# Halved weight split for input units 1 and 3, a two-part load of the first constant table, and later placement of three output-product steps

A Trainium2 kernel in raw Bass, reviewed for correctness before it was run.

## The reference

~~~python
import jax, jax.numpy as jnp
from jax import lax
import numpy as np
D_MODEL = 1024
BATCH = 1
SEQ = 512
DEPTH = 1
DEC_BATCH = 8
DEC_SEQ = 4
PAST_LEN = 4096
PAGE_SIZE = 128
RET_HEADS = 4
RET_DK = 128
RET_DV = 128
GLA_HEADS = 4
GLA_DK = 64
GLA_DV = 128
GLA_GATE_RANK = 16
GLA_GATE_TAU = 16.0
D_FF = 2816
CONV_WIDTH = 3
CHUNK = 64
ROPE_BASE = 10000.0
EPS = 1e-6
SPLIT_SIZES = (RET_HEADS * RET_DK, RET_HEADS * RET_DK, RET_HEADS * RET_DV, RET_HEADS * RET_DV,
               GLA_HEADS * GLA_DK, GLA_HEADS * GLA_DK, GLA_HEADS * GLA_DV, GLA_HEADS * GLA_DV,
               GLA_GATE_RANK, D_MODEL, D_MODEL)
D_IN = (2 * RET_HEADS * RET_DK + 2 * RET_HEADS * RET_DV + 2 * GLA_HEADS * GLA_DK
        + 2 * GLA_HEADS * GLA_DV + GLA_GATE_RANK + 2 * D_MODEL)
kernel_name = 'hybrid_retention_gla_convffn_step'
def rmsnorm(x, g):
    xf = x.astype(jnp.float32)
    y = xf * lax.rsqrt(jnp.mean(xf * xf, axis=-1, keepdims=True) + EPS)
    return (y * g.astype(jnp.float32)).astype(x.dtype)
def group_rmsnorm(o, g):
    B, L, H, dv = o.shape
    of = o.astype(jnp.float32)
    y = of * lax.rsqrt(jnp.mean(of * of, axis=-1, keepdims=True) + EPS)
    y = y.reshape(B, L, H * dv) * g.astype(jnp.float32)
    return y.astype(o.dtype)
def rotary(t, pos):
    half = t.shape[-1] // 2
    inv = ROPE_BASE ** (-jnp.arange(half, dtype=jnp.float32) / half)
    ang = pos[:, None] * inv[None, :]
    cos = jnp.cos(ang)[None, :, None, :]
    sin = jnp.sin(ang)[None, :, None, :]
    tf = t.astype(jnp.float32)
    t1, t2 = tf[..., :half], tf[..., half:]
    out = jnp.concatenate([t1 * cos - t2 * sin, t1 * sin + t2 * cos], axis=-1)
    return out.astype(t.dtype)
def chunked_gated_linear(q, k, v, log_a, s0):
    B, L, H, dk = q.shape
    dv = v.shape[-1]
    C = CHUNK if L % CHUNK == 0 else L
    n = L // C
    def to_chunks(t):
        return t.astype(jnp.float32).reshape(B, n, C, H, t.shape[-1]).transpose(1, 0, 3, 2, 4)
    qc, kc, vc, ac = to_chunks(q), to_chunks(k), to_chunks(v), to_chunks(log_a)
    mask = jnp.tril(jnp.ones((C, C), dtype=bool))
    def step(S, inp):
        qi, ki, vi, ai = inp
        b = jnp.cumsum(ai, axis=2)
        b_last = b[:, :, -1:, :]
        q_dec = qi * jnp.exp(b)
        k_dec = ki * jnp.exp(-b)
        scores = jnp.einsum('bhid,bhjd->bhij', q_dec, k_dec)
        scores = jnp.where(mask, scores, 0.0)
        o = (jnp.einsum('bhij,bhjv->bhiv', scores, vi)
             + jnp.einsum('bhid,bhdv->bhiv', q_dec, S))
        k_tail = ki * jnp.exp(b_last - b)
        S_new = (jnp.exp(b_last[:, :, 0, :])[..., None] * S
                 + jnp.einsum('bhjd,bhjv->bhdv', k_tail, vi))
        return S_new, o
    S, o = lax.scan(step, s0.astype(jnp.float32), (qc, kc, vc, ac))
    o = o.transpose(1, 0, 3, 2, 4).reshape(B, L, H, dv)
    return o.astype(v.dtype), S.astype(s0.dtype)
def causal_dwconv(u, prev, w, b):
    L = u.shape[1]
    ext = jnp.concatenate([prev.astype(u.dtype), u], axis=1)
    out = b + ext[:, 0:L] * w[0]
    for i in range(1, CONV_WIDTH):
        out = out + ext[:, i:i + L] * w[i]
    return out, ext[:, -(CONV_WIDTH - 1):]
def split_cols(p):
    outs, start = [], 0
    for s in SPLIT_SIZES:
        outs.append(p[..., start:start + s])
        start += s
    return outs
def layer(x, pos, s_ret, s_gla, conv_prev, ln1, w_in, w_gate_up, b_gate_up, g_ret, g_gla,
          w_ret_out, w_gla_out, w_o, ln2, w_up, conv_w, conv_b, w_down):
    B, L, _ = x.shape
    n = rmsnorm(x, ln1)
    proj = n @ w_in
    rq, rk, rv, rg, gq, gk, gv, gg, ga, m_r, m_g = split_cols(proj)
    rq = rotary(rq.reshape(B, L, RET_HEADS, RET_DK), pos)
    rk = rotary(rk.reshape(B, L, RET_HEADS, RET_DK), pos) * (RET_DK ** -0.5)
    rv = rv.reshape(B, L, RET_HEADS, RET_DV)
    log_gamma = jnp.log(1.0 - 2.0 ** (-5.0 - jnp.arange(RET_HEADS, dtype=jnp.float32)))
    log_g = jnp.broadcast_to(log_gamma[None, None, :, None], (B, L, RET_HEADS, RET_DK))
    o_r, s_ret_new = chunked_gated_linear(rq, rk, rv, log_g, s_ret)
    y_r = (group_rmsnorm(o_r, g_ret) * jax.nn.silu(rg)) @ w_ret_out
    z = (ga @ w_gate_up + b_gate_up).astype(jnp.float32)
    log_a = (jax.nn.log_sigmoid(z) / GLA_GATE_TAU).reshape(B, L, GLA_HEADS, GLA_DK)
    gq = gq.reshape(B, L, GLA_HEADS, GLA_DK) * (GLA_DK ** -0.5)
    gk = gk.reshape(B, L, GLA_HEADS, GLA_DK)
    gv = gv.reshape(B, L, GLA_HEADS, GLA_DV)
    o_g, s_gla_new = chunked_gated_linear(gq, gk, gv, log_a, s_gla)
    y_g = (group_rmsnorm(o_g, g_gla) * jax.nn.silu(gg)) @ w_gla_out
    mix = jax.nn.sigmoid(m_r) * y_r + jax.nn.sigmoid(m_g) * y_g
    h = x + mix @ w_o
    n2 = rmsnorm(h, ln2)
    up = n2 @ w_up
    u, vv = up[..., :D_FF], up[..., D_FF:]
    uc, conv_tail = causal_dwconv(u, conv_prev, conv_w, conv_b)
    h = h + (jax.nn.gelu(uc, approximate=False) * vv) @ w_down
    return h, s_ret_new, s_gla_new, conv_tail
def setup_inputs(seed: int = 0) -> dict:
    key = jax.random.key(seed)
    ks = jax.random.split(key, 24)
    f32 = jnp.float32
    def nrm(k, shape, scale):
        return jax.random.normal(k, shape, f32) * scale
    def gain(k, shape):
        return 1.0 + 0.02 * jax.random.normal(k, shape, f32)
    return {
        'x_prompt': nrm(ks[0], (BATCH, SEQ, D_MODEL), 1.0),
        'x_sample': nrm(ks[1], (DEC_BATCH, DEC_SEQ, D_MODEL), 1.0),
        'state_ret': nrm(ks[2], (DEPTH, DEC_BATCH, RET_HEADS, RET_DK, RET_DV), 0.3),
        'state_gla': nrm(ks[3], (DEPTH, DEC_BATCH, GLA_HEADS, GLA_DK, GLA_DV), 0.3),
        'cache_conv': nrm(ks[4], (DEPTH, DEC_BATCH, CONV_WIDTH - 1, D_FF), 1.0),
        'ln1': gain(ks[5], (DEPTH, D_MODEL)),
        'w_in': nrm(ks[6], (DEPTH, D_MODEL, D_IN), D_MODEL ** -0.5),
        'w_gate_up': nrm(ks[7], (DEPTH, GLA_GATE_RANK, GLA_HEADS * GLA_DK), GLA_GATE_RANK ** -0.5),
        'b_gate_up': nrm(ks[8], (DEPTH, GLA_HEADS * GLA_DK), 0.1),
        'g_ret': gain(ks[9], (DEPTH, RET_HEADS * RET_DV)),
        'g_gla': gain(ks[10], (DEPTH, GLA_HEADS * GLA_DV)),
        'w_ret_out': nrm(ks[11], (DEPTH, RET_HEADS * RET_DV, D_MODEL), (RET_HEADS * RET_DV) ** -0.5),
        'w_gla_out': nrm(ks[12], (DEPTH, GLA_HEADS * GLA_DV, D_MODEL), (GLA_HEADS * GLA_DV) ** -0.5),
        'w_o': nrm(ks[13], (DEPTH, D_MODEL, D_MODEL), D_MODEL ** -0.5),
        'ln2': gain(ks[14], (DEPTH, D_MODEL)),
        'w_up': nrm(ks[15], (DEPTH, D_MODEL, 2 * D_FF), D_MODEL ** -0.5),
        'conv_w': nrm(ks[16], (DEPTH, CONV_WIDTH, D_FF), CONV_WIDTH ** -0.5),
        'conv_b': nrm(ks[17], (DEPTH, D_FF), 0.02),
        'w_down': nrm(ks[18], (DEPTH, D_FF, D_MODEL), D_FF ** -0.5),
        'ln_f': gain(ks[19], (D_MODEL,)),
    }
def reference(x_prompt, x_sample, state_ret, state_gla, cache_conv, ln1, w_in, w_gate_up,
              b_gate_up, g_ret, g_gla, w_ret_out, w_gla_out, w_o, ln2, w_up, conv_w, conv_b,
              w_down, ln_f):
    Bp, Lp, _ = x_prompt.shape
    Ls = x_sample.shape[1]
    dt = x_prompt.dtype
    pos_p = jnp.arange(Lp, dtype=jnp.float32)
    pos_s = PAST_LEN + jnp.arange(Ls, dtype=jnp.float32)
    hp, hs = x_prompt, x_sample
    rp, rs, gp, gs, cp, cs = [], [], [], [], [], []
    for l in range(DEPTH):
        wl = (ln1[l], w_in[l], w_gate_up[l], b_gate_up[l], g_ret[l], g_gla[l], w_ret_out[l],
              w_gla_out[l], w_o[l], ln2[l], w_up[l], conv_w[l], conv_b[l], w_down[l])
        zr = jnp.zeros((Bp, RET_HEADS, RET_DK, RET_DV), dt)
        zg = jnp.zeros((Bp, GLA_HEADS, GLA_DK, GLA_DV), dt)
        zc = jnp.zeros((Bp, CONV_WIDTH - 1, D_FF), dt)
        hp, sr_p, sg_p, cv_p = layer(hp, pos_p, zr, zg, zc, *wl)
        hs, sr_s, sg_s, cv_s = layer(hs, pos_s, state_ret[l], state_gla[l], cache_conv[l], *wl)
        rp.append(sr_p); rs.append(sr_s)
        gp.append(sg_p); gs.append(sg_s)
        cp.append(cv_p); cs.append(cv_s)
    y_prompt = rmsnorm(hp, ln_f)
    y_sample = rmsnorm(hs, ln_f)
    return (y_prompt, y_sample, jnp.stack(rp), jnp.stack(rs), jnp.stack(gp), jnp.stack(gs),
            jnp.stack(cp), jnp.stack(cs))
_drawn_inputs = setup_inputs
def setup_inputs(seed=0):
    import zlib
    import numpy as np
    out = dict(_drawn_inputs(seed))
    spreads = {}
    factors = {'g_ret': 8.0, 'g_gla': 8.0, 'ln2': 2.74, 'conv_b': 5.473, 'ln_f': 2.84}
    for name, (base, spread) in spreads.items():
        noise = np.random.default_rng([zlib.crc32(name.encode()), seed]).standard_normal(out[name].shape)
        drawn = base * np.exp(spread * noise) if base else spread * noise
        out[name] = __import__('jax').numpy.asarray(drawn.astype(out[name].dtype))
    for name, factor in factors.items():
        out[name] = (out[name] * factor).astype(out[name].dtype)
    return out
~~~

## The kernel before

This version passed the check below.

Parts that the change does not touch are left out, as marked.

~~~python
from contextlib import ExitStack
import numpy as np
import concourse.bass as bass
from concourse import mybir
F32 = mybir.dt.float32
F32R = mybir.dt.float32r
U32 = mybir.dt.uint32
ALU = mybir.AluOpType
ACT = mybir.ActivationFunctionType
P = 128
D_MODEL, SEQ, DEC_BATCH, DEC_SEQ, PAST_LEN = 1024, 512, 8, 4, 4096
HEADS, RET_DK, DV, GLA_DK, RANK = 4, 128, 128, 64, 16
D_FF, CONV_WIDTH, CHUNK, EPS = 2816, 3, 64, 1e-6
NS = DEC_BATCH * DEC_SEQ
NT = SEQ + NS
HALF = NT // 2
NJ = SEQ // P
NC = SEQ // CHUNK
KD = D_MODEL // P
KF = D_FF // P
UC = 256
EXT = 2 + SEQ + DEC_BATCH * (DEC_SEQ + 2)
CONV = EXT - 2
RQ, RK, RV, RG, GQ, GK, GV, GG, GA, MR = 0, 512, 1024, 1536, 2048, 2304, 2560, 3072, 3584, 3600
MG = MR + D_MODEL
HEAD_UNITS = [("gq", GQ), ("gk", GK), ("ga", GA), ("gv", GV), ("gv", GV + UC), ("rq", RQ), ("rq", RQ + UC),
              ("rk", RK), ("rk", RK + UC), ("rv", RV), ("rv", RV + UC), ("gg", GG), ("gg", GG + UC),
              ("rg", RG), ("rg", RG + UC)]
U_GA = 2
U_GATE = len(HEAD_UNITS)
GATES = [("gate", 0, 0), ("gate", 1, 0), ("out", None, 0)]
for _q in range(1, 4):
    GATES += [("four", 0, _q), ("three", 0, _q), ("four", 1, _q), ("three", 1, _q), ("out", None, _q)]
U_BLOCK = U_GATE + 3
U_WO = U_GATE + len(GATES)
U_UP = U_WO + 4
UPS = []
for _i in range(KF // 2):
    UPS += [("u", _i)] + ([("four", _i), ("three", _i)] if 1 <= _i <= 8 else [("v", _i)])
U_DOWN = U_UP + len(UPS)
UP_BLOCKS = range(1, 9)
KH = KF // 2
MD = 4
RING = 5
PARTS = 7 * MD
V_LN1, V_LN2, V_LNF, V_GRET, V_GGLA, V_CW, V_CB = 0, 8, 16, 24, 28, 32, 32 + 3 * KF
NV = V_CB + KF
C1_ID, C1_ONE, C1_EPS, C1_N = 0, 128, 256, 264
C2_DS, C2_QD, C2_TL, C2_TLS, C2_BM, C2_U, C2_U4, C2_PICK, C2_N = 0, 128, 256, 260, 264, 272, 400, 432, 464
def constants():
    f = np.float32
    c1 = np.zeros((P, C1_N), f)
    c1[:, C1_ID:C1_ID + P] = np.eye(P)
    c1[:, C1_ONE:C1_ONE + P] = 1.0
    c1[:, C1_EPS] = EPS
    c2 = np.zeros((P, C2_N), np.float64)
# ... lines 57 to 71 left out
    c2[:3 * NS, C2_BM:C2_BM + DEC_BATCH] = np.tile(s[:, None] // DEC_SEQ == np.arange(DEC_BATCH)[None, :], (3, 1))
# ... lines 73 to 96 left out
    return {n: k for k, n in enumerate(names)}
PSUM_STEPS = ("rstd1", "vec", "cache", "v", "z", "zs", "b", "kt", "gs", "gt", "gu", "gx", "go", "gw", "gn", "rk", "rs", "ro", "rw", "rp", "rn")
def middle_order():
    after = {
        (1, 0): [("vec",)], (1, 1): [("cache",)], (2, 1): [("sc",)], (3, 0): [("z",)], (3, 1): [("v", 0)],
        (4, 0): [("v", 1)], (4, 1): [("b", 0), ("v", 2), ("ex", 0), ("ws", 0), ("ws", 1)],
        (5, 0): [("v", 3)], (5, 1): [("kt", 0), ("ws", 2), ("gs", 0), ("rope", 0)],
        (6, 0): [("gu", 0), ("gt", 0), ("rope", 1)], (6, 1): [("go", 0), ("rope", 2)],
        (7, 0): [("b", 1), ("rope", 3)], (7, 1): [("ex", 1), ("rope", 4)],
        (8, 0): [("kt", 1), ("ws", 3), ("gs", 1), ("rope", 5)], (8, 1): [("gu", 1), ("gt", 1), ("rope", 6)],
        (9, 0): [("go", 1), ("rope", 7)], (9, 1): [("v", 4), ("gsq", 0)],
        (10, 0): [("ws", 4), ("v", 5), ("gn", 0), ("gsq", 1)],
        (10, 1): [("gn", 1), ("v", 6), ("gsq", 2)],
        (11, 1): [("rx", 0), ("rw", 0)],
        (12, 0): [("gn", 3), ("rsq", 0)],
        (12, 1): [("ro", 1), ("sl", 0), ("sl", 1), ("sl", 2), ("y1", 0), ("y1", 1)],
        (13, 0): [("rs", 2), ("rp", 2), ("ri", 0), ("y1", 2)],
        (13, 1): [("ro", 2), ("sl", 3), ("sl", 4), ("sl", 5), ("y1", 3), ("y2", 1)],
        (14, 0): [("y2", 2), ("y2", 3), ("y1", 4)],
        (14, 1): [("rn", 3), ("sl", 6), ("sl", 7), ("ri", 3), ("y2", 5), ("y1", 6), ("y1", 7), ("y2", 6), ("y2", 7)],
    }
    within = {
        (3, 0): {6: [("za",)]}, (3, 1): {2: [("zs",), ("la",)]},
        (7, 0): {2: [("gx", 0)], 5: [("gy", 0), ("gw", 0)]}, (7, 1): {3: [("gw", 1)]},
        (9, 1): {2: [("gx", 1)], 5: [("gy", 1), ("gw", 2)]},
        (10, 1): {4: [("gw", 3), ("rk", 0), ("gi", 0)]}, (11, 0): {4: [("rs", 0), ("rp", 0), ("gi", 1)]},
        (11, 1): {2: [("v", 7)], 4: [("ro", 0)]}, (12, 0): {4: [("gn", 2), ("rk", 1), ("gsq", 3), ("gi", 2)]},
        (12, 1): {4: [("rs", 1), ("rp", 1), ("gi", 3)]},
        (13, 0): {4: [("rx", 1), ("rw", 1)], 5: [("rk", 2)], 6: [("rn", 0), ("rsq", 1)]},
        (13, 1): {4: [("rn", 1), ("ri", 1), ("y2", 0)]},
        (14, 0): {4: [("rx", 2), ("rw", 2), ("rsq", 2)], 5: [("rk", 3)]},
        (14, 1): {1: [("rs", 3)], 2: [("rp", 3)], 4: [("rn", 2), ("ro", 3), ("ri", 2)], 6: [("rx", 3), ("rw", 3), ("rsq", 3), ("y1", 5), ("y2", 4)]},
    }
    order = [("n1",), ("split", 1)]
    for u in range(U_GATE):
        for j in ((1,) if HEAD_UNITS[u][0] == "ga" else (0, 1)):
            for k, steps in within.get((u, j), {}).items():
                order.append(("mh", u, j, k))
                order += steps
            order.append(("mt", u, j))
            early = u < 2 or u >= 11
            if j == 1 and early:
                order.append(("split", u + 2))
            if (u, j) == (1, 1):
                order.append(("rstd1",))
            if (u, j) == (0, 1):
                order.append(("sq1",))
            order += after.get((u, j), [])
            if j == 1 and not early:
                order.append(("split", u + 2))
    return order
def build(nc, A, O):
    USE = aux_uses()
    ORDER = middle_order()
    ctx = ExitStack()
    base = (nc.sbuf_base + 31) // 32 * 32
    T = NT * 4
    def at(name, shape, off, dt=F32):
        return nc.alloc_sbuf_tensor_at(name, shape, dt, offset=base + off)
    UB = KD * UC * 4
# ... lines 157 to 166 left out
    AB = KH * P * 4
# ... lines 168 to 182 left out
    R = o + T
# ... lines 184 to 187 left out
    VB = (NJ + 1) * HEADS * DV * 4
# ... lines 189 to 193 left out
    C = vr_o + VB
# ... lines 195 to 245 left out
    END = o + (KF * 18 * 4 + 31) // 32 * 32 + P * 4 + 2 * NS * 4
# ... lines 247 to 272 left out
    g_sums = nc.dram_tensor("g_sums", [P, 2, 3, 4, 4 * P], F32).ap()
    gact = at("gact", [P, KF, NT], R)
    BB = KH * HALF * 4
    bhi = [at(f"bhi{s}", [P, KH, HALF], R + KF * T + 2 * s * BB, F32R) for s in range(2)]
    blo = [at(f"blo{s}", [P, KH, HALF], R + KF * T + (2 * s + 1) * BB, F32R) for s in range(2)]
    TB = R + KF * T + 2 * BB
    HB = HALF * 4
# ... lines 280 to 286 left out
    v_sums = nc.dram_tensor("v_sums", [P, len(UP_BLOCKS), 4, 4 * P], F32).ap()
    first.append(at("first2", [P, KH, P], R + KF * T + 3 * BB))
    w_sums = nc.dram_tensor("w_sums", [4, P, KH, MD * P], F32).ap()
# ... lines 290 to 307 left out
    mm = ctx.enter_context(nc.psum_tensor("mm", [P, 4, 512], F32))
    ax = ctx.enter_context(nc.psum_tensor("ax", [P, 4, 512], F32))
    def slot(j):
        return mm[:, 2 * j:2 * j + 2, 0:HALF]
    def halves(t):
        return t.rearrange("p (a b) -> p a b", a=2)
    def bank(name, b):
        return ax[:, 2 * (USE[name] % 2) + b, :]
    def bank2(name):
        k = 2 * (USE[name] % 2)
        return ax[:, k:k + 2, 0:HALF]
    def sem(name):
        return ctx.enter_context(nc.semaphore(name))
    ln1_in = sem("ln1_in")
    zeros_ready = sem("zeros_ready")
    c1_in, c2_in, vec_in, cache_in, rope_in, wg_in = map(sem, ("c1_in", "c2_in", "vec_in", "cache_in", "rope_in", "wg_in"))
    x_in = [sem(f"x_in{j}") for j in range(NJ + 1)]
    w0_in = [sem(f"w0_in{c}") for c in range(NJ)]
    landed = [sem(f"landed{s}") for s in range(2)]
    hi_ready, lo_ready = sem("hi_ready"), sem("lo_ready")
    hi0_part, lo0_part = sem("hi0_part"), sem("lo0_part")
    hi1_part = sem("hi1_part")
    filled = [sem(f"filled{j}") for j in range(2)]
    drained = [sem(f"drained{j}") for j in range(2)]
    aux_filled = [sem(f"aux_filled{j}") for j in range(2)]
    aux_drained = [sem(f"aux_drained{j}") for j in range(2)]
    part_done, part_added = sem("part_done"), sem("part_added")
    sum_begun = [sem(f"sum_begun{i}") for i in range(4)]
    sum_done = [sem(f"sum_done{i}") for i in range(4)]
    ring_in = [sem(f"ring_in{i}") for i in range(RING)]
    first2_in = sem("first2_in")
    b_hi, b_lo, t_ready = map(sem, ("b_hi", "b_lo", "t_ready"))
    finx_ready = sem("finx_ready")
    gap_clear = sem("gap_clear")
    act_step, dve_step, pool_step = sem("act_step"), sem("dve_step"), sem("pool_step")
    n_hi, n_lo = sem("n_hi"), sem("n_lo")
    x_kept = sem("x_kept")
    sq8_done, acc1_done = sem("sq8_done"), sem("acc1_done")
    sq_done, acc_done = sem("sq_done"), sem("acc_done")
    rstd_ready = sem("rstd_ready")
# ... lines 348 to 378 left out
    HALVES = (slice(0, HALF), slice(HALF, NT))
    PAIR = (slice(0, GLA_DK), slice(GLA_DK, P))
    LOWER, UPPER = slice(0, KH), slice(KH, KF)
    PIECES = (slice(0, 4), slice(4, 8), slice(8, KH))
    B_OF = ((LOWER, HALVES[1]), (LOWER, HALVES[1]), (LOWER, HALVES[0]), (LOWER, HALVES[1]),
            (UPPER, HALVES[1]), (UPPER, HALVES[0]), (UPPER, HALVES[1]))
    T_UP = KH + KH // 2 + 1
    def sums_for(p, i):
        return {1: T_UP, 2: T_UP, 3: T_UP + i + 1, 6: T_UP + 3 + i + 1}.get(p)
    SQUARES = ((16, 4, 0), (17, 5, 0), (18, 6, 0), (19, 7, 0), (20, 0, 1), (21, 1, 1), (21, 0, 0), (22, 2, 1), (22, 1, 0),
# ... lines 389 to 398 left out
    A_OF = ((0, 0), S_1, S_3, S_2, (1, 0), S_4, (1, 1))
    W_DOWN = A["w_down"][0].rearrange("(k p) n -> p k n", p=P)
    def w_block(kh, mh, m):
        return W_DOWN[:, KH * kh:KH * (kh + 1), P * (MD * mh + m):P * (MD * mh + m + 1)]
    SUM_ROWS = (slice(0, 3), slice(3, 6), slice(6, 9), slice(9, KH))
# ... lines 404 to 413 left out
    def added(f, h):
        return ((21 + f, 17 + f), (16, 21 + f))[f >= MD][h]
    def fills(j, u):
        return u + 1 if j == 1 or u < 2 else u
    F0 = [fills(j, U_GATE - 1) for j in range(2)]
    FW = [n + 10 for n in F0]
    FU = [n + 4 for n in FW]
    FD = [n + KF - len(UP_BLOCKS) for n in FU]
    BLOCK_BANKS = (0, 1, 0, 3, 1, 2, 3)
# ... lines 423 to 427 left out
    PIECED = [u for u in range(U_BLOCK, U_DOWN) if u < U_WO or gate_kind(u) in ("four", "three")
# ... lines 429 to 463 left out
    W_UP = A["w_up"][0].rearrange("(k p) n -> p k n", p=P)
# ... lines 465 to 469 left out
    W_IN = A["w_in"][0].rearrange("(k p) n -> p k n", p=P)
# ... lines 471 to 489 left out
    def states_out(h):
        return bank(("ro", h), 1)[:, 2 * DV:4 * DV].rearrange("p (e v) -> p e v", e=2)
    def gla_out(h):
        return gqk[:, h // 2 + 2 * (1 - h % 2), :]
    NORMS = [s for s in ORDER if s[0] in ("gn", "rn")]
    LAST_AUX = [n for n in USE if USE["rstd2"] - 2 <= USE[n] < USE["rstd2"]]
    def normed(s):
        return gla_out(s[1]) if s[0] == "gn" else qk[:, s[1], :]
    def y_parts(n):
        h = n % HEADS
        return ysil[n], (HEADS + h if n < HEADS else h), \
            ("gn", h) if n < HEADS else ("rn", h)
    def vdst(h):
        big, small = (vg, vgs) if h < HEADS else (vr, vrs)
        c = (h % HEADS) * DV
        return big[:, :, c:c + DV], small[:, c:c + DV]
    @block.sync
    def _(sp):
        sp.dma_start(c1[:, :], A["c1"]).then_inc(c1_in, 16)
        sp.dma_start(x_smp[:, :], A["x_sample"].rearrange("b t d -> (b t) d")).then_inc(x_in[NJ], 16)
        xp = A["x_prompt"][0].rearrange("(j p) d -> p j d", p=P)
        w_in = A["w_in"][0].rearrange("(k p) n -> p k n", p=P)
        for c in range(NJ):
            f = slice(2 * P * c, 2 * P * (c + 1))
            sp.dma_start(x_nat[:, :, f], xp[:, :, f]).then_inc(x_in[c], 16)
            sp.dma_start(raw[0][:, 2 * c:2 * c + 2, :], w_in[:, 2 * c:2 * c + 2, HEAD_UNITS[0][1]:HEAD_UNITS[0][1] + UC]
                         ).then_inc(w0_in[c], 16)
        w_o = A["w_o"][0].rearrange("(k p) n -> p k n", p=P)
        w_up = A["w_up"][0].rearrange("(k p) n -> p k n", p=P)
        w_down = A["w_down"][0].rearrange("(k p) n -> p k n", p=P)
        w_ret = A["w_ret_out"][0].rearrange("(k p) n -> p k n", p=P)
        w_gla = A["w_gla_out"][0].rearrange("(k p) n -> p k n", p=P)
        def load(s, free, first, second, n1=4, n2=4):
            if free is not None:
                if not isinstance(free, int):
                    free = sp.snap(free)
                sp.wait_ge(lo_ready, free)
            sp.dma_start(raw[s][:, 0:n1, :], first).then_inc(landed[s], 16)
            sp.dma_start(raw[s][:, n1:n1 + n2, :], second).then_inc(landed[s], 16)
        def cols(w, c):
            return w[:, 0:4, bass.ds(c, UC)], w[:, 4:8, bass.ds(c, UC)]
        begun = [(i, k) for i in (S_3, S_1, S_4) for k in range(len(SUM_ROWS))]
        def begin_sums(n):
            for i, k in begun[2 * n:2 * n + 2]:
                block = {S_1: (0, 1), S_3: (0, 0), S_4: (1, 0)}[i]
                sp.dma_start(sum_rows(i, k), block_rows(*block, k)).then_inc(sum_begun[i], 16)
        gs_copies = [(G_3, (0, 0)), (G_1, (0, 1)), (G_4, (1, 0))]
        for u, (_, c) in enumerate(HEAD_UNITS[1:], 1):
# ... lines 538 to 546 left out
            if c == GA:
                sp.wait_ge(lo_ready, u - 1)
                for k in (0, 4):
                    sp.dma_start(raw[u % 2][:, k:k + 4, 0:RANK], w_in[:, k:k + 4, GA:GA + RANK]).then_inc(landed[u % 2], 16)
                continue
            load(u % 2, u - 1 if u >= 2 else None, *cols(w_in, c))
        def block_load(u, kind, w, c, sums):
            to = flat(raw[u % 2])
            sp.wait_ge(lo_ready, u - 1)
            if kind == "four":
                sp.dma_start(to[:, 0:512].rearrange("p (k c) -> p k c", c=P), w[:, 0:4, c:c + P]).then_inc(landed[u % 2], 16)
                sp.dma_start(to[:, 512:2048], sums[:, 0:3].rearrange("p i c -> p (i c)")).then_inc(landed[u % 2], 16)
            else:
                sp.dma_start(to[:, 0:512], sums[:, G_4]).then_inc(landed[u % 2], 16)
                sp.dma_start(to[:, 512:1536].rearrange("p (k c) -> p k c", c=UC), w[:, 4:8, c:c + UC]
                             ).then_inc(landed[u % 2], 16)
        for n, (kind, g, q) in enumerate(GATES):
            u = U_GATE + n
# ... lines 565 to 593 left out
        for m in range(2):
            w = w_block(0, 0, m)
            sp.wait_ge(lo_ready, U_DOWN - 1 + m)
            sp.dma_start(first[m][:, 0:6, :], w[:, 0:6, :]).then_inc(landed[1 - m], 16)
            sp.dma_start(first[m][:, 6:KH, :], w[:, 6:KH, :]).then_inc(landed[1 - m], 16)
        sp.dma_start(first[2][:, :, :], w_block(0, 0, 2)).then_inc(first2_in, 16)
        def ring_load(u):
# ... lines 601 to 610 left out
        for j in range(2):
            sp.wait_ge(filled[j], FD[j])
        for u in range(3, 3 + RING):
            ring_load(u)
# ... lines 615 to 631 left out
    def _(pool):
# ... lines 633 to 683 left out
        for s in ORDER:
# ... lines 685 to 734 left out
            elif s[0] == "rk" and s[1] > 0:
                aux_wait_filled(pool, ("ro", s[1] - 1))
                decayed_queries(s[1])
                key_low(s, rks, 2 + s[1] + 1, (rvm_ready, s[1] + 1))
# ... lines 739 to 826 left out
    def _(act):
# ... lines 828 to 830 left out
        def hi(u, s, landed_count, slot_free=None):
            act.wait_ge(landed[s], landed_count - (32 if s == 0 else 0))
            if slot_free is not None:
                act.wait_ge(*slot_free)
            if u == U_GA:
                for f in range(KD):
                    ins = act.activation(wga[:, f, 0:RANK], raw[s][:, f, 0:RANK], ACT.Copy, scale=ln1[:, f:f + 1])
                    if f == KD - 1:
                        ins.then_inc(hi_ready, 1)
                    else:
                        st.did(ins)
                return
            run(whi[s][:, :, :], raw[s][:, :, :], ACT.Copy, hi_ready)
        act.dma_start(lnrow[:, :], A["ln1"][0].rearrange("(r p) -> r p", p=P)).then_inc(ln1_in, 16)
        aux_wait_filled(act, "ln1")
        run(ln1[:, :], bank("ln1", 0)[:, 0:KD], ACT.Copy, drained_sem("ln1"))
        def square(f, places):
            n = squares[0]
            if n > 1:
                act.wait_ge(acc_done, n - 1)
            run(places[n % 2][:, :], resid[:, f, :], ACT.Square, sq_done)
            squares[0] += 1
        squares = [0]
        def root(name, width):
            aux_wait_filled(act, name)
            run(halves(rstd[:, :]), bank2(name), ACT.Sqrt, drained_sem(name), scale=1.0 / width, bias=eps)
        def first_high(c):
            ks = slice(2 * c, 2 * c + 2)
            act.wait_ge(w0_in[c], 16)
            run(whi[0][:, ks, :], raw[0][:, ks, :], ACT.Copy, hi0_part if c < NJ - 1 else hi_ready)
        norms = 0
        for s in ORDER:
            k = s[0]
            if s == ("split", 1):
                act.wait_ge(landed[1], 32)
                run(whi[1][:, 0:4, :], raw[1][:, 0:4, :], ACT.Copy, hi1_part)
                run(whi[1][:, 4:8, :], raw[1][:, 4:8, :], ACT.Copy, hi_ready)
            elif k == "split":
                u = s[1]
                hi(u, u % 2, 32 * (u // 2 + 1), (filled[1], fills(1, u - 2)) if u >= 2 else None)
            elif k == "n1":
                aux_wait_drained(act, "ln1")
                aux_wait_drained(act, ("x", NJ))
                first_high(0)
                for c in range(NJ):
                    f = 2 * c
                    aux_wait_filled(act, ("x", c))
                    run(resid[:, f, 0:SEQ], bank(("x", c), 0), ACT.Copy, x_kept)
                    act.wait_ge(x_kept, c + 1)
                    run(nhi[:, f, :], resid[:, f, :], ACT.Copy, n_hi, scale=ln1[:, f:f + 1])
                    aux_wait_drained(act, ("x", c))
                    run(nhi[:, f + 1, :], resid[:, f + 1, :], ACT.Copy, n_hi, scale=ln1[:, f + 1:f + 2])
                    if c < NJ - 1:
                        first_high(c + 1)
# ... lines 885 to 893 left out
            elif k == "mt" and s[1] < 2:
                _, u, j = s
                act.wait_ge(filled[j], fills(j, u))
                run(halves(gqk[:, 2 * u + j, :]), slot(j), ACT.Copy, drained[j])
            elif k == "rstd1":
# ... lines 899 to 949 left out
            elif k in ("gsq", "rsq"):
                aux_wait_drained(act, ("go", s[1] // 2) if k == "gsq" else ("ro", s[1]))
                if k == "gsq":
                    aux_wait_drained(act, ("gx", s[1] // 2))
# ... lines 954 to 965 left out
            elif k == "rope":
                i = s[1]
                act.wait_ge(drained[i % 2], fills(i % 2, 5 + i // 2))
                if i > 0:
                    act.wait_ge(qk_ready, i)
# ... lines 971 to 973 left out
            elif k == "ro":
# ... lines 975 to 977 left out
                else:
                    aux_wait_filled(act, ("ro", h - 1))
                act.wait_ge(states_done, h + 1)
                run(rso[:, :, :], states_out(h), ACT.Copy, states_kept)
# ... lines 982 to 986 left out
            elif k == "sl":
                n = s[1]
                u, j = 11 + n // 2, n % 2
                act.wait_ge(drained[j], fills(j, u))
                run(y_parts(n)[0][:, :], y_parts(n)[0][:, :], ACT.Silu, silu_done)
            elif k == "y2":
# ... lines 993 to 998 left out
        def next_hi(u):
            v, s = u + 2, u % 2
            if v not in PIECED:
                hi(v, s, 32 * (v // 2 + 1), weights_free(u))
                return
            act.wait_ge(landed[s], 32 * (v // 2 + 1) - (32 if s == 0 else 0))
            act.wait_ge(*weights_free(u))
            for c, ready in zip(pieces(v), (ghi_part, hi_ready)):
# ... lines 1007 to 1031 left out
        for n, (kind, g, q) in enumerate(GATES):
# ... lines 1033 to 1048 left out
            elif kind == "out":
                for j in range(2):
# ... lines 1051 to 1056 left out
                    if q == 0 and j == 0:
                        act.wait_ge(filled[1], F0[1] + 2)
                        t_high(tsum, thigh, 2)
                        t_high(tsum, thigh, 3)
# ... lines 1061 to 1219 left out
    def _(dve):
        st = Steps(dve, dve_step)
        def lo(u, s, count):
            dve.wait_ge(hi_ready, count)
            if u == U_GA:
                dve.memset(wga[:, :, RANK:NS], 0.0).then_inc(lo_ready, 1)
# ... lines 1226 to 1228 left out
        def scaled(out, j, count):
            dve.wait_ge(filled[j], count)
            dve.tensor_tensor(halves(out), slot(j), halves(rstd[:, :]), ALU.mult).then_inc(drained[j], 1)
        def inverse(out, name, done):
# ... lines 1233 to 1238 left out
            if first:
                dve.tensor_copy(out[:, :], places[n % 2][:, :]).then_inc(acc_done, 1)
            else:
                dve.wait_ge(acc_done, n)
                dve.tensor_tensor(out[:, :], out[:, :], places[n % 2][:, :], ALU.add).then_inc(acc_done, 1)
            adds[0] += 1
        dve.memset(zeros[:, :], 0.0).then_inc(zeros_ready, 1)
        aux_wait_filled(dve, ("x", NJ))
        dve.tensor_copy(resid[:, :, SEQ:NT], bank(("x", NJ), 0)[:, 0:KD * NS].rearrange("p (f t) -> p f t", f=KD)
                        ).then_inc(drained_sem(("x", NJ)), 1)
        def first_low(c):
            ks = slice(2 * c, 2 * c + 2)
            dve.wait_ge(*((hi0_part, c + 1) if c < NJ - 1 else (hi_ready, 1)))
            dve.tensor_tensor(wlo[0][:, ks, :], raw[0][:, ks, :], whi[0][:, ks, :].bitcast(F32), ALU.subtract
                              ).then_inc(lo0_part if c < NJ - 1 else lo_ready, 1)
        norms = 0
        for s in ORDER:
            k = s[0]
            if s == ("split", 1):
                dve.wait_ge(hi1_part, 1)
                st.did(dve.tensor_tensor(wlo[1][:, 0:4, :], raw[1][:, 0:4, :], whi[1][:, 0:4, :].bitcast(F32), ALU.subtract))
                dve.wait_ge(hi_ready, 2)
                dve.tensor_tensor(wlo[1][:, 4:8, :], raw[1][:, 4:8, :], whi[1][:, 4:8, :].bitcast(F32), ALU.subtract
                                  ).then_inc(lo_ready, 1)
            elif k == "split":
                lo(s[1], s[1] % 2, s[1] + 1)
            elif k == "n1":
                aux_wait_drained(dve, "ln1")
                aux_wait_drained(dve, ("x", NJ))
                first_low(0)
                for c in range(NJ):
                    f = 2 * c
                    aux_wait_filled(dve, ("x", c))
                    dve.tensor_copy(resid[:, f + 1, 0:SEQ], bank(("x", c), 1)).then_inc(drained_sem(("x", c)), 1)
                    dve.wait_ge(n_hi, f + 1)
                    dve.scalar_tensor_tensor(nlo[:, f, :], resid[:, f, :], ln1[:, f:f + 1], nhi[:, f, :].bitcast(F32),
                                             op0=ALU.mult, op1=ALU.subtract).then_inc(n_lo, 1)
                    dve.wait_ge(n_hi, f + 2)
                    dve.scalar_tensor_tensor(nlo[:, f + 1, :], resid[:, f + 1, :], ln1[:, f + 1:f + 2],
                                             nhi[:, f + 1, :].bitcast(F32), op0=ALU.mult, op1=ALU.subtract
# ... lines 1279 to 1293 left out
            elif k == "sc":
                for j in range(2):
                    dve.wait_ge(drained[j], fills(j, 1))
                st.did(dve.tensor_tensor(gqk[:, :, :], gqk[:, :, :], rstd[:, :].unsqueeze(1).to_broadcast([P, 4, NT]),
                                         ALU.mult))
            elif k == "mt" and s[1] >= 2:
                _, u, j = s
                kind, n = HEAD_UNITS[u][0], fills(j, u)
                if kind == "ga":
                    dve.wait_ge(ones_row, 1)
                    dve.wait_ge(filled[1], n)
                    for i, r in enumerate((slice(0, 3 * NS), slice(3 * NS, 3 * NS + RANK))):
                        ins = dve.tensor_tensor(halves(ga[r, :]), slot(1)[r], halves(rstd[r, :]), ALU.mult)
# ... lines 1307 to 1417 left out
            elif k == "rope":
# ... lines 1419 to 1421 left out
                dve.wait_ge(swapped, i + 1)
                dve.wait_ge(drained[i % 2], fills(i % 2, 5 + i // 2))
                st.did(dve.tensor_tensor(rsn[:, :], swp[:, :], sinT[:, :], ALU.mult))
                st.did(dve.tensor_tensor(qk[:, i, :], qk[:, i, :], cosT[:, :], ALU.mult))
                st.wait()
                dve.tensor_tensor(qk[:, i, :], qk[:, i, :], rsn[:, :], ALU.add).then_inc(qk_ready, 1)
            elif k == "rk":
                h = s[1]
                aux_wait_filled(dve, s)
                aux_wait_filled(dve, ("rp", h - 1) if h else ("gw", 3))
                st.did(dve.tensor_scalar(rkn[:, :, :], bank(s, 0).rearrange("p (j c) -> p j c", j=NJ),
                                         c2[:, C2_TL + h:C2_TL + h + 1], None, ALU.mult))
# ... lines 1434 to 1437 left out
            elif k == "rs":
# ... lines 1439 to 1441 left out
                aux_wait_filled(dve, s)
                aux_wait_filled(dve, ("ro", h - 1) if h else ("go", 1))
                st.did(dve.tensor_tensor(rsc[:, :, :], bank(s, 0).rearrange("p (j i) -> p j i", j=NJ),
                                         dec[h // 2][:, h % 2, 0:1, :].to_broadcast([P, NJ, P]), ALU.mult))
                dve.tensor_tensor(rss[:, :], bank(s, 1)[0:NS, 0:NS], c2[0:NS, C2_DS + NS * h:C2_DS + NS * (h + 1)],
                                  ALU.mult).then_inc(drained_sem(s), 1)
            elif k == "rp":
                h = s[1]
                aux_wait_filled(dve, s)
                aux_wait_filled(dve, ("ro", h - 1) if h else ("gx", 1))
                st.did(dve.tensor_copy(rsp[:, 0, :], bank(s, 0)[:, 0:DV]))
                for j in range(1, NJ):
# ... lines 1454 to 1469 left out
            elif k == "y1":
                n = s[1]
                t, _, norm = y_parts(n)
                dve.wait_ge(silu_done, n + 1)
                dve.wait_ge(o_ready, NORMS.index(norm) + 1)
                dve.tensor_tensor(t[:, :], t[:, :], normed(norm), ALU.mult).then_inc(y_prod, 1)
            elif k == "y2":
# ... lines 1477 to 1481 left out
        def next_lo(u):
# ... lines 1483 to 1486 left out
            for i, c in enumerate(pieces(v)):
                dve.wait_ge(*((hi_ready, v + 1) if i else (ghi_part, first_piece(v))))
                dve.tensor_tensor(flat(wlo[s])[:, c], flat(raw[s])[:, c], flat(whi[s])[:, c].bitcast(F32), ALU.subtract
                                  ).then_inc(lo_ready if i else glo_part, 1)
# ... lines 1491 to 1520 left out
        for n, (kind, g, q) in enumerate(GATES):
# ... lines 1522 to 1537 left out
            elif kind == "out":
                for j in range(2):
                    m = 2 * q + j
                    for b in range(2):
                        dve.wait_ge(gate_done, 4 * q + 3 + j)
                        dve.wait_ge(filled[b], F0[b] + outs(q) + 1 + j)
                        if b == 0:
                            dve.wait_ge(*((m_lo, m) if j else (lo_ready, u + 1)))
# ... lines 1546 to 1584 left out
        for n in range(4):
            u = U_WO + n
            for j in range(2):
                f = 2 * n + j
                dve.wait_ge(filled[j], FW[j] + n + 1)
                dve.tensor_tensor(halves(resid[:, f, :]), slot(j), halves(resid[:, f, :]), ALU.add).then_inc(drained[j], 1)
                dve.wait_ge(n_hi, KD + f + 1)
# ... lines 1592 to 1605 left out
        def up_pair(i):
            x, blocked, b = up_unit(i), i in UP_BLOCKS, up_block(i)
            out = gact[:, 2 * i, :], gact[:, 2 * i + 1, :]
            for j in range(2):
                t = i * 2 + j
                dve.wait_ge(conv_done, t + 1)
                dve.wait_ge(ext_prev, t + 1)
                dve.wait_ge(filled[j], up_fills(j, i) + 1)
                st.did(dve.tensor_tensor(ext[:, 2:2 + HALF], mm[:, 2 * j, 0:HALF], rstd[:, 0:HALF], ALU.mult))
                st.did(dve.tensor_tensor(ext[:, 2 + HALF:2 + SEQ], mm[:, 2 * j + 1, 0:SEQ - HALF], rstd[:, HALF:SEQ],
# ... lines 1616 to 1641 left out
            for j in range(2):
                t = i * 2 + j
                dve.wait_ge(gl_scaled, t + 1)
                if not blocked:
                    dve.wait_ge(filled[j], up_fills(j, i) + 2)
                    dve.tensor_tensor(halves(out[j]), slot(j), halves(gl[j][:, :]), ALU.mult).then_inc(drained[j], 1)
                elif j == 0:
# ... lines 1649 to 1701 left out
        def low_part(u):
            w, _ = source(u)
            s = (U_DOWN + u) % 2
            dve.wait_ge(hi_ready, U_DOWN + u + 1)
            dve.tensor_tensor(dlo[s][:, :, :], w[:, :, :], dhi[s][:, :, :].bitcast(F32), ALU.subtract).then_inc(lo_ready, 1)
        def low_piece(p, i):
# ... lines 1708 to 1771 left out
    def _(pe):
# ... lines 1773 to 1816 left out
        keep_busy(8)
        pe.wait_ge(c1_in, 16)
        pe.wait_ge(ln1_in, 16)
        aux_take(pe, "ln1")
# ... lines 1821 to 1838 left out
        def first_unit(c):
            pe.wait_ge(*((lo0_part, c + 1) if c < NJ - 1 else (lo_ready, 1)))
            for js in ((0, 1),) if c < NJ - 1 else ((0,), (1,)):
                for k in (2 * c, 2 * c + 1):
                    for m, (w, x) in enumerate(((whi[0], nhi), (wlo[0], nhi), (whi[0], nlo))):
                        pe.wait_ge(*((n_lo, k + 1) if x is nlo else (n_hi, k + 1)))
                        for j in js:
# ... lines 1846 to 1849 left out
                            if k == KD - 1 and m == 2:
                                ins.then_inc(filled[j], 1)
        for c in range(NJ):
            turn_x(c)
# ... lines 1854 to 1873 left out
        for s in ORDER:
            k = s[0]
            if k in ("mt", "mh"):
# ... lines 1877 to 1885 left out
                    product(j, u % 2, j, every[k_done:s[3]], nhi, nlo, first=k_done == 0, last=False)
                    k_done = s[3]
                    continue
                ins = gate_product() if kind == "ga" else product(j, u % 2, j, every[k_done:], nhi, nlo, first=k_done == 0)
                ins.then_inc(filled[j], 1)
                k_done = 0
            elif k == "vec":
                pe.wait_ge(vec_in, 112)
                aux_take(pe, "vec")
                turn(bank("vec", 0)[:, 0:NV], vrow[:, :], filled_sem("vec"))
            elif k == "cache":
                pe.wait_ge(cache_in, 16)
                aux_take(pe, "cache")
                for t in range(KF):
                    turn(bank("cache", 0)[:, 16 * t:16 * (t + 1)], cache[:, P * t:P * (t + 1)],
                         filled_sem("cache") if t == KF - 1 else None)
            elif k == "rstd1":
                pe.wait_ge(acc1_done, 1)
                summed("rstd1", acc)
            elif k == "v":
                h = s[1]
                u, j = (3 if h < HEADS else 7) + h // 2, h % 2
                pe.wait_ge(drained[j], fills(j, u))
                turn_tokens(s, vst[h % 2])
            elif k in ("za", "z"):
                s = ("z",)
                if k == "za":
                    pe.wait_ge(wg_in, 80)
                    pe.wait_ge(drained[1], fills(1, 2))
                    aux_take(pe, s)
                for j in range(2) if k == "za" else range(2, NJ):
                    small(bank(s, j // 2)[:, 256 * (j % 2):256 * (j % 2 + 1)], ga[:, P * j:P * (j + 1)],
                          wg[:, :], done=filled_sem(s) if j == NJ - 1 else None)
            elif k == "zs":
                aux_take(pe, s)
                small(bank(s, 0)[0:NS, 0:256], ga[:, SEQ:NT], wg[:, :], done=filled_sem(s))
            elif k == "b":
# ... lines 1923 to 2005 left out
            elif k in ("gn", "rn"):
                pe.wait_ge(osq_done, NORMS.index(s) + 1)
                summed(s, gsq)
            elif k == "rk":
# ... lines 2010 to 2026 left out
            elif k == "ro":
                h = s[1]
                aux_wait_drained(pe, ("rs", h))
                aux_take(pe, s)
                sample_states(h)
# ... lines 2032 to 2034 left out
            elif k == "rx":
                h = s[1]
                s = ("ro", h)
                aux_wait_drained(pe, ("rp", h))
                pe.wait_ge(rqd_ready, h + 1)
                for j in range(1, NJ):
# ... lines 2041 to 2082 left out
        for n, (kind, g, q) in enumerate(GATES):
            u = U_GATE + n
            if kind == "gate":
                pe.wait_ge(lo_ready, u + 1)
                for j in range(2):
                    pe.wait_ge(drained[j], F0[j] + g)
                    product(j, u % 2, j, every, nhi, nlo).then_inc(filled[j], 1)
            elif kind == "out":
                for j in range(2):
                    for b in range(2):
# ... lines 2093 to 2100 left out
                        if n == 2 and j == 0 and b == 0:
                            pe.wait_ge(y_lo, 2 * HEADS)
                        product(b, u % 2, j, every[4 * b:4 * b + 4], yhi, ylo).then_inc(filled[b], 1)
            elif kind == "four":
                if u == U_BLOCK:
# ... lines 2106 to 2113 left out
        with pe.Fori(0, 2) as it:
            for n in range(2):
                u = U_WO + n
                pe.wait_ge(lo_ready, it * 2 + (u + 1))
                for j in range(2):
                    pe.wait_ge(drained[j], it * 2 + (FW[j] + n))
                    ready = (lambda kx: pe.wait_ge(m_lo, kx + 1)) if n == 0 and j == 0 else None
                    product(j, u % 2, j, every, mhi, mlo, ready=ready).then_inc(filled[j], 1)
        def up_first(kx):
            pe.wait_ge(n_lo, KD + kx + 1)
# ... lines 2124 to 2126 left out
        for n, (kind, i) in enumerate(UPS):
            u = U_UP + n
            if kind in ("u", "v"):
                for j in range(2):
# ... lines 2131 to 2136 left out
                    else:
                        pe.wait_ge(lo_ready, u + 1)
                        ins = product(j, u % 2, j, every, nhi, nlo, ready=up_first if n == 0 and j == 0 else None)
                    ins.then_inc(filled[j], 1)
            elif kind == "four":
                if i == 1:
# ... lines 2143 to 2229 left out
INPUTS = ["x_prompt", "x_sample", "state_ret", "state_gla", "cache_conv", "ln1", "w_in", "w_gate_up", "b_gate_up",
          "g_ret", "g_gla", "w_ret_out", "w_gla_out", "w_o", "ln2", "w_up", "conv_w", "conv_b", "w_down", "ln_f"]
OUTPUTS = [(1, SEQ, D_MODEL), (DEC_BATCH, DEC_SEQ, D_MODEL), (1, 1, HEADS, RET_DK, DV), (1, DEC_BATCH, HEADS, RET_DK, DV),
           (1, 1, HEADS, GLA_DK, DV), (1, DEC_BATCH, HEADS, GLA_DK, DV), (1, 1, CONV_WIDTH - 1, D_FF),
           (1, DEC_BATCH, CONV_WIDTH - 1, D_FF)]
def kernel(**inputs):
# ... lines 2236 to 2239 left out
    for name, a in [(n, inputs[n]) for n in INPUTS] + list(zip(("c1", "c2", "decay", "rope"), constants())):
        a = np.ascontiguousarray(a)
        arrays[f"in_{name}"] = a
        aps[name] = nc.dram_tensor(f"in_{name}", a.shape, mybir.dt.from_np(a.dtype), kind="ExternalInput").ap()
    outs = [nc.dram_tensor(f"out_{i}", shape, F32, kind="ExternalOutput").ap() for i, shape in enumerate(OUTPUTS)]
# ... lines 2245 to 2248 left out
~~~

## The change

The change shortens the start of the kernel and smooths the end of the input projection. The identity part of `c1` is loaded first, and the ones and epsilon columns follow behind the x and first-weight loads, with a second wait before the first use of the ones. Unit 3's high/low weight split now runs in two halves like unit 1's, so that VectorE can start on the first half while ScalarE works on the second. Three `y1`/`y2` steps move behind `("ro", 3)`, so that the retention chain of the last head is not held up.

~~~diff
--- before.py
+++ after.py
@@ -27,8 +27,9 @@
               ("rk", RK), ("rk", RK + UC), ("rv", RV), ("rv", RV + UC), ("gg", GG), ("gg", GG + UC),
               ("rg", RG), ("rg", RG + UC)]
 U_GA = 2
 U_GATE = len(HEAD_UNITS)
+IN_HALVES = (1, 3)
 GATES = [("gate", 0, 0), ("gate", 1, 0), ("out", None, 0)]
 for _q in range(1, 4):
     GATES += [("four", 0, _q), ("three", 0, _q), ("four", 1, _q), ("three", 1, _q), ("out", None, _q)]
 U_BLOCK = U_GATE + 3
@@ -111,9 +112,8 @@
         (12, 0): [("gn", 3), ("rsq", 0)],
         (12, 1): [("ro", 1), ("sl", 0), ("sl", 1), ("sl", 2), ("y1", 0), ("y1", 1)],
         (13, 0): [("rs", 2), ("rp", 2), ("ri", 0), ("y1", 2)],
         (13, 1): [("ro", 2), ("sl", 3), ("sl", 4), ("sl", 5), ("y1", 3), ("y2", 1)],
-        (14, 0): [("y2", 2), ("y2", 3), ("y1", 4)],
         (14, 1): [("rn", 3), ("sl", 6), ("sl", 7), ("ri", 3), ("y2", 5), ("y1", 6), ("y1", 7), ("y2", 6), ("y2", 7)],
     }
     within = {
         (3, 0): {6: [("za",)]}, (3, 1): {2: [("zs",), ("la",)]},
@@ -124,9 +124,9 @@
         (12, 1): {4: [("rs", 1), ("rp", 1), ("gi", 3)]},
         (13, 0): {4: [("rx", 1), ("rw", 1)], 5: [("rk", 2)], 6: [("rn", 0), ("rsq", 1)]},
         (13, 1): {4: [("rn", 1), ("ri", 1), ("y2", 0)]},
         (14, 0): {4: [("rx", 2), ("rw", 2), ("rsq", 2)], 5: [("rk", 3)]},
-        (14, 1): {1: [("rs", 3)], 2: [("rp", 3)], 4: [("rn", 2), ("ro", 3), ("ri", 2)], 6: [("rx", 3), ("rw", 3), ("rsq", 3), ("y1", 5), ("y2", 4)]},
+        (14, 1): {1: [("rs", 3)], 2: [("rp", 3)], 4: [("rn", 2), ("ro", 3), ("y2", 2), ("y2", 3), ("y1", 4), ("ri", 2)], 6: [("rx", 3), ("rw", 3), ("rsq", 3), ("y1", 5), ("y2", 4)]},
     }
     order = [("n1",), ("split", 1)]
     for u in range(U_GATE):
         for j in ((1,) if HEAD_UNITS[u][0] == "ga" else (0, 1)):
@@ -325,9 +325,9 @@
     w0_in = [sem(f"w0_in{c}") for c in range(NJ)]
     landed = [sem(f"landed{s}") for s in range(2)]
     hi_ready, lo_ready = sem("hi_ready"), sem("lo_ready")
     hi0_part, lo0_part = sem("hi0_part"), sem("lo0_part")
-    hi1_part = sem("hi1_part")
+    half_high = sem("half_high")
     filled = [sem(f"filled{j}") for j in range(2)]
     drained = [sem(f"drained{j}") for j in range(2)]
     aux_filled = [sem(f"aux_filled{j}") for j in range(2)]
     aux_drained = [sem(f"aux_drained{j}") for j in range(2)]
@@ -504,17 +504,18 @@
         c = (h % HEADS) * DV
         return big[:, :, c:c + DV], small[:, c:c + DV]
     @block.sync
     def _(sp):
-        sp.dma_start(c1[:, :], A["c1"]).then_inc(c1_in, 16)
+        sp.dma_start(c1[:, 0:C1_ONE], A["c1"][:, 0:C1_ONE]).then_inc(c1_in, 16)
         sp.dma_start(x_smp[:, :], A["x_sample"].rearrange("b t d -> (b t) d")).then_inc(x_in[NJ], 16)
         xp = A["x_prompt"][0].rearrange("(j p) d -> p j d", p=P)
         w_in = A["w_in"][0].rearrange("(k p) n -> p k n", p=P)
         for c in range(NJ):
             f = slice(2 * P * c, 2 * P * (c + 1))
             sp.dma_start(x_nat[:, :, f], xp[:, :, f]).then_inc(x_in[c], 16)
             sp.dma_start(raw[0][:, 2 * c:2 * c + 2, :], w_in[:, 2 * c:2 * c + 2, HEAD_UNITS[0][1]:HEAD_UNITS[0][1] + UC]
                          ).then_inc(w0_in[c], 16)
+        sp.dma_start(c1[:, C1_ONE:C1_N], A["c1"][:, C1_ONE:C1_N]).then_inc(c1_in, 16)
         w_o = A["w_o"][0].rearrange("(k p) n -> p k n", p=P)
         w_up = A["w_up"][0].rearrange("(k p) n -> p k n", p=P)
         w_down = A["w_down"][0].rearrange("(k p) n -> p k n", p=P)
         w_ret = A["w_ret_out"][0].rearrange("(k p) n -> p k n", p=P)
@@ -860,11 +861,14 @@
             run(whi[0][:, ks, :], raw[0][:, ks, :], ACT.Copy, hi0_part if c < NJ - 1 else hi_ready)
         norms = 0
         for s in ORDER:
             k = s[0]
-            if s == ("split", 1):
-                act.wait_ge(landed[1], 32)
-                run(whi[1][:, 0:4, :], raw[1][:, 0:4, :], ACT.Copy, hi1_part)
+            if k == "split" and s[1] in IN_HALVES:
+                u = s[1]
+                act.wait_ge(landed[1], 32 * (u // 2 + 1))
+                if u >= 2:
+                    act.wait_ge(filled[1], fills(1, u - 2))
+                run(whi[1][:, 0:4, :], raw[1][:, 0:4, :], ACT.Copy, half_high)
                 run(whi[1][:, 4:8, :], raw[1][:, 4:8, :], ACT.Copy, hi_ready)
             elif k == "split":
                 u = s[1]
                 hi(u, u % 2, 32 * (u // 2 + 1), (filled[1], fills(1, u - 2)) if u >= 2 else None)
@@ -1253,12 +1257,13 @@
                               ).then_inc(lo0_part if c < NJ - 1 else lo_ready, 1)
         norms = 0
         for s in ORDER:
             k = s[0]
-            if s == ("split", 1):
-                dve.wait_ge(hi1_part, 1)
+            if k == "split" and s[1] in IN_HALVES:
+                u = s[1]
+                dve.wait_ge(half_high, IN_HALVES.index(u) + 1)
                 st.did(dve.tensor_tensor(wlo[1][:, 0:4, :], raw[1][:, 0:4, :], whi[1][:, 0:4, :].bitcast(F32), ALU.subtract))
-                dve.wait_ge(hi_ready, 2)
+                dve.wait_ge(hi_ready, u + 1)
                 dve.tensor_tensor(wlo[1][:, 4:8, :], raw[1][:, 4:8, :], whi[1][:, 4:8, :].bitcast(F32), ALU.subtract
                                   ).then_inc(lo_ready, 1)
             elif k == "split":
                 lo(s[1], s[1] % 2, s[1] + 1)
@@ -1900,8 +1905,9 @@
                     turn(bank("cache", 0)[:, 16 * t:16 * (t + 1)], cache[:, P * t:P * (t + 1)],
                          filled_sem("cache") if t == KF - 1 else None)
             elif k == "rstd1":
                 pe.wait_ge(acc1_done, 1)
+                pe.wait_ge(c1_in, 32)
                 summed("rstd1", acc)
             elif k == "v":
                 h = s[1]
                 u, j = (3 if h < HEADS else 7) + h // 2, h % 2
~~~

## The check

The check is the build for the chip, then a run in the instruction-level simulator with its race detector on. The run must end, and the outputs must be finite and agree with the reference within bounds. The ways it can end:

A. it passes
B. a data race: two accesses to the same memory (SBUF, PSUM or DRAM) that nothing orders, a PSUM bank conflict among them
C. a semaphore race: a wait that different increments can meet, or an increment or clear that is not ordered with a wait and can change what the wait sees
D. deadlock or hang: instructions wait on each other for ever, whether the build finds the cycle, the simulator stops, or the run times out
E. NaN or inf turns up in an output or on the way
F. wrong values: finite, but they differ from the reference by more than the check allows
G. a read of memory that was never written or still holds another tile's data, or an access out of bounds
H. the build refuses the kernel: no space, an operand or instruction that the hardware rules do not allow, or a check of the builder such as low-precision accumulation
I. the chip stops the program with an error

## The review, before the run

**Halved split of unit 3.**
- `("split", 3)` follows `("mt", 1, 1)` in ORDER. ScalarE waits `landed[1]` for 32 * (3 // 2 + 1) = 64, the value the old `hi` call used. It then waits `filled[1]` for `fills(1, 1)` = 2 before it overwrites `whi[1]`.
- VectorE waits `half_high` for `IN_HALVES.index(3) + 1` = 2, then `hi_ready` for 4. Units 0, 1, 2 and 3 each raise `hi_ready` once, in that order, so 4 is right. `lo_ready` still rises once for the unit.
- Overwriting `wlo[1]` is ordered by ScalarE's wait on `filled[1]`, carried over by `half_high`.
- The reload of `raw[1]` for unit 5 waits `lo_ready` 4. That is the pattern unit 1 already used before unit 3's load.
- The second `half_high` increment cannot overtake the wait for 1. ScalarE first needs unit 1's matmuls, these need `lo_ready` 2, and that follows VectorE's first wait. Safe.

**Moved `y1`/`y2` steps.**
- The order among `y2` steps stays 0 to 7, and among `y1` steps 0 to 7, so `y_prod` keeps its meaning. `NORMS` is built from `gn`/`rn` only and does not change.
- The steps run later on ScalarE and VectorE. The visible waits of `rs`, `rp`, `rn` and `ro` do not depend on them. PE's visible consumer is the later `pe.wait_ge(y_lo, 2 * HEADS)`. No cycle is visible.

**The two loads of `c1`.**
- Bytes: `0:C1_ONE` is the identity and `C1_ONE:C1_N` holds ones and epsilon. The two ranges are disjoint and cover the table.
- The visible early transposes need only the identity. The first visible use of the ones is `summed("rstd1", acc)`, now behind `pe.wait_ge(c1_in, 32)`. ScalarE's `root` reads epsilon after `aux_wait_filled(act, name)`, so it inherits that wait. No unwritten read is visible here.

**The semaphore `c1_in` deserves the least trust.**
- Before, one DMA raised it to 16. Now two DMAs on the sync queue each add 16, and PE still starts with `pe.wait_ge(c1_in, 16)`.
- Nothing holds back the second DMA until that wait has passed. SP issues the x loads and the `w0` loads, then the second `c1` piece, with no wait between them. Both `c1` transfers can be in flight while PE is at its wait for 16.
- The Trainium skill, "DMA: Bandwidth & Descriptors", says that up to 16 engines finish a DMA independently and each posts +1. It also says that completion is not FIFO per issuing engine, and that two in-flight DMAs sharing a semaphore can fill each other's count.
- With numbers: eight engines that have finished both pieces give 8 * 2 = 16, while the other eight have finished neither. The wait passes with half of the identity's partitions missing. Taking each DMA as one +16 event, either DMA can meet the wait.
- The wait for 32 is sound because it needs all increments. It does not repair the earlier wait for 16.
- The rest of the visible code avoids this shape. `x_in[c]` and `w0_in[c]` have one semaphore per separately awaited DMA. `vec_in` 112, `wg_in` 80 and `landed` in steps of 32 wait for whole groups, and a `landed` slot is reloaded only after `lo_ready` shows that the previous group was consumed.
- The intervening loads make the bad order unlikely in simulated time. A race detector works from ordering, though, and no order exists between PE's wait for 16 and the second increment. A separate semaphore for the second piece would close it.

**Other points.** Shapes, dtypes and PSUM banks are otherwise unchanged. The arithmetic is the same, so numerics should hold. The main way to pass is a detector that takes same-queue DMA completions as ordered.

Chances: A 0.20, B 0.05, C 0.68, D 0.02, E 0.01, F 0.01, G 0.02, H 0.01, I 0.00.

Forecast: C

## The result

The version failed with a semaphore race.

~~~text
SemaphoreRace: SP (I-208) increments semaphore 102:c1_in from 16 to 32 and is not ordered after PE (I-3922)'s wait for it >= 16, which can be met by SP (I-198) (incremented it to 16) and also by this update: on hardware the wait may pass after either.
~~~

## The repair

A later version passed the same check. Against the failing version:

~~~diff
--- before.py
+++ after.py
@@ -314,19 +314,19 @@
     def bank(name, b):
         return ax[:, 2 * (USE[name] % 2) + b, :]
     def bank2(name):
         k = 2 * (USE[name] % 2)
         return ax[:, k:k + 2, 0:HALF]
     def sem(name):
         return ctx.enter_context(nc.semaphore(name))
     ln1_in = sem("ln1_in")
     zeros_ready = sem("zeros_ready")
-    c1_in, c2_in, vec_in, cache_in, rope_in, wg_in = map(sem, ("c1_in", "c2_in", "vec_in", "cache_in", "rope_in", "wg_in"))
+    c1_in, ones_in, c2_in, vec_in, cache_in, rope_in, wg_in = map(sem, ("c1_in", "ones_in", "c2_in", "vec_in", "cache_in", "rope_in", "wg_in"))
     x_in = [sem(f"x_in{j}") for j in range(NJ + 1)]
     w0_in = [sem(f"w0_in{c}") for c in range(NJ)]
     landed = [sem(f"landed{s}") for s in range(2)]
     hi_ready, lo_ready = sem("hi_ready"), sem("lo_ready")
     hi0_part, lo0_part = sem("hi0_part"), sem("lo0_part")
     half_high = sem("half_high")
     filled = [sem(f"filled{j}") for j in range(2)]
     drained = [sem(f"drained{j}") for j in range(2)]
     aux_filled = [sem(f"aux_filled{j}") for j in range(2)]
@@ -508,19 +508,19 @@
         sp.dma_start(c1[:, 0:C1_ONE], A["c1"][:, 0:C1_ONE]).then_inc(c1_in, 16)
         sp.dma_start(x_smp[:, :], A["x_sample"].rearrange("b t d -> (b t) d")).then_inc(x_in[NJ], 16)
         xp = A["x_prompt"][0].rearrange("(j p) d -> p j d", p=P)
         w_in = A["w_in"][0].rearrange("(k p) n -> p k n", p=P)
         for c in range(NJ):
             f = slice(2 * P * c, 2 * P * (c + 1))
             sp.dma_start(x_nat[:, :, f], xp[:, :, f]).then_inc(x_in[c], 16)
             sp.dma_start(raw[0][:, 2 * c:2 * c + 2, :], w_in[:, 2 * c:2 * c + 2, HEAD_UNITS[0][1]:HEAD_UNITS[0][1] + UC]
                          ).then_inc(w0_in[c], 16)
-        sp.dma_start(c1[:, C1_ONE:C1_N], A["c1"][:, C1_ONE:C1_N]).then_inc(c1_in, 16)
+        sp.dma_start(c1[:, C1_ONE:C1_N], A["c1"][:, C1_ONE:C1_N]).then_inc(ones_in, 16)
         w_o = A["w_o"][0].rearrange("(k p) n -> p k n", p=P)
         w_up = A["w_up"][0].rearrange("(k p) n -> p k n", p=P)
         w_down = A["w_down"][0].rearrange("(k p) n -> p k n", p=P)
         w_ret = A["w_ret_out"][0].rearrange("(k p) n -> p k n", p=P)
         w_gla = A["w_gla_out"][0].rearrange("(k p) n -> p k n", p=P)
         def load(s, free, first, second, n1=4, n2=4):
             if free is not None:
                 if not isinstance(free, int):
                     free = sp.snap(free)
@@ -1900,19 +1900,19 @@
                 turn(bank("vec", 0)[:, 0:NV], vrow[:, :], filled_sem("vec"))
             elif k == "cache":
                 pe.wait_ge(cache_in, 16)
                 aux_take(pe, "cache")
                 for t in range(KF):
                     turn(bank("cache", 0)[:, 16 * t:16 * (t + 1)], cache[:, P * t:P * (t + 1)],
                          filled_sem("cache") if t == KF - 1 else None)
             elif k == "rstd1":
                 pe.wait_ge(acc1_done, 1)
-                pe.wait_ge(c1_in, 32)
+                pe.wait_ge(ones_in, 16)
                 summed("rstd1", acc)
             elif k == "v":
                 h = s[1]
                 u, j = (3 if h < HEADS else 7) + h // 2, h % 2
                 pe.wait_ge(drained[j], fills(j, u))
                 turn_tokens(s, vst[h % 2])
             elif k in ("za", "z"):
                 s = ("z",)
                 if k == "za":
~~~

## Which parts matter

Each of these was run through the same check:

- only the part of the repair at lines 323 to 323 (from `c1_in, c2_in, vec_in, cache_in, rope_in, wg_in = map(sem, ("c1_in", "c`) of the failing version: failed with a semaphore race, as before
- the repair without its part at lines 517 to 517 (from `sp.dma_start(c1[:, C1_ONE:C1_N], A["c1"][:, C1_ONE:C1_N]).then_inc(c1_`) of the failing version: failed with a semaphore race, as before
- the repair without its part at lines 1909 to 1909 (from `pe.wait_ge(c1_in, 32)`) of the failing version: deadlocked ("DeadlockException: Deadlock detected! / simulate(): machine quiescent with 12 timeline(s) still parked — deadlock: /   core 0 I-1117: parked on SemWait { wait: SyncWait { sync_type: semaphore, id: 130, ant_name: Some("aux_filled1"), wait_mode: sem_ge_imm, wait_value: Some(4), wait_reg: None }, receive_overhead_ns: 8 }")

## Why

The failing version splits the load of `c1` into two DMAs that share one semaphore. The first is `sp.dma_start(c1[:, 0:C1_ONE], A["c1"][:, 0:C1_ONE]).then_inc(c1_in, 16)`. The second, after the x and first-weight loads, is `sp.dma_start(c1[:, C1_ONE:C1_N], A["c1"][:, C1_ONE:C1_N]).then_inc(c1_in, 16)`.

The tool's instruction numbers fit this. After I-198 come the `x_smp` load and four trips of two loads each. That is nine DMAs, so the second `c1` piece is I-208.

PE's first visible wait is still `pe.wait_ge(c1_in, 16)`, which is meant to mean that the identity has landed. Between I-198 and I-208 the sync queue has no wait, so SP can issue the second piece before PE has passed that wait. PE's wait therefore stands beside two increments of 16, and either can bring `c1_in` to 16. If increments of the second piece were counted toward the 16, PE could go on with only part of the identity landed. That is the message: SP (I-208) "is not ordered after PE (I-3922)'s wait for it >= 16".

In the version before, one DMA carried the whole table and was the only visible increment of `c1_in`. A wait for 16 then meant the whole table.

The later `pe.wait_ge(c1_in, 32)` needs both increments, so it cannot pass early. It does nothing for the earlier wait for 16.

**The repair.** Three lines work together.
- The second DMA now ends in `.then_inc(ones_in, 16)`. This removes the fault: `c1_in` again has one visible producer and stops at 16. With this part left out, the run fails with the same race.
- The wait before `summed("rstd1", acc)` becomes `pe.wait_ge(ones_in, 16)`. It takes no part in the race but must follow the move. With it left out, the semaphore race is no longer the reported failure and the run deadlocks.
- The declaration of `ones_in` only creates the semaphore. Alone it leaves the race as it was.

**The deadlock run.** In PE's code order, `pe.wait_ge(c1_in, 16)` comes first and passes. PE then reaches `pe.wait_ge(c1_in, 32)` in the `rstd1` step, ahead of `summed("rstd1", acc)`. The only visible increment left brings `c1_in` to 16, so PE holds there. The printed waiter, I-1117, wants `aux_filled1` at 4. It is most likely a consumer placed after that sum in code order. The table that maps steps to banks is left out, so that identity is an inference.

This is a cure and not a silencing. Each of the two waits for 16 now names the one DMA whose bytes it needs.

The rest of the change has nothing to do with the fault. `IN_HALVES`, `half_high` and the moved `y1` and `y2` steps are the same in the failing version and in the one that passed.

In the simulated run the increments came in the good order: the message has I-198 bring `c1_in` to 16 and I-208 bring it from 16 to 32. The fault it reports is that nothing enforces that order.

## On a chip

It could do harm on a chip: the Trainium skill's page "DMA: Bandwidth & Descriptors" says that a DMA's up to 16 engines each add 1 as they finish, and that two DMAs in flight on one semaphore can fill each other's count. PE could then transpose with an identity that has only partly landed and give wrong values. The loads issued between the two pieces make this less likely, and nothing shown measures it.

## The review in hindsight

The review named the fault and chose its letter. The deciding step was "Nothing holds back the second DMA until that wait has passed", read together with the unchanged `pe.wait_ge(c1_in, 16)`. It judged the two waits on `c1_in` separately: the wait for 32 needs every increment, the wait for 16 can be met by either. It also proposed a separate semaphore for the second piece, which is the repair that passed.

It left one doubt open, "a detector that takes same-queue DMA completions as ordered", and gave passing 0.20 for it. The result settles this: the detector reported the race although both DMAs were issued from SP.

Its findings that unit 3's halved split and the moved steps were safe fit the later version, which kept both unchanged and passed.

## What to carry to other kernels

When one load is split into pieces that are awaited separately, it is enough to give each piece its own semaphore, or to keep the later piece from being issued until every wait for the earlier piece has passed. A wait for the full total of a shared semaphore needs every increment, but a wait for part of it can be met by either piece when both may be in flight, even when both come from one queue. When an increment moves to a new semaphore, move every wait that counted it as well, or that wait may never pass.
